# A change to a kernel

A Trainium2 kernel in Tile for eight cores. Each change is traced through the code before it is run; then its result is given, and at the end why.

## The inputs

From the reference program:

~~~python
D_MODEL = 1024
BATCH = 1
SEQ = 128
DEPTH = 1
DEC_BATCH = 1
DEC_SEQ = 1024
PAST_LEN = 128
GRID_W = 64
N_HEADS = 8
N_KV_HEADS = 2
HEAD_DIM = 128
GROUP = N_HEADS // N_KV_HEADS
ATTN_WIDTH = N_HEADS * HEAD_DIM
KV_WIDTH = N_KV_HEADS * HEAD_DIM
POOL_WINDOWS = (2, 4, 8, 16)
N_POOL_GROUPS = 4
POOL_GROUP_DIM = 128
POOL_WIDTH = N_POOL_GROUPS * POOL_GROUP_DIM
IN_WIDTH = ATTN_WIDTH + 2 * KV_WIDTH + POOL_WIDTH + 2 * D_MODEL
SPLITS = (ATTN_WIDTH, ATTN_WIDTH + KV_WIDTH, ATTN_WIDTH + 2 * KV_WIDTH,
          ATTN_WIDTH + 2 * KV_WIDTH + POOL_WIDTH, ATTN_WIDTH + 2 * KV_WIDTH + POOL_WIDTH + D_MODEL)
D_FF = 2816
N_MOD = 9
ROPE_THETA = 10000.0
Q_BLOCK = 128
LN_EPS = 1e-6
RMS_EPS = 1e-6
ALPHA = (2.0 * DEPTH) ** 0.25
BETA = (8.0 * DEPTH) ** -0.25
kernel_name = "hybrid_flow_prefix_gqa_pool_macaron"
~~~

The reference program's inputs, by name, type and shape, before any split over the cores:

~~~text
x_prompt: bfloat16 [1, 128, 1024]
x_sample: bfloat16 [1, 1024, 1024]
cache_k: bfloat16 [1, 1, 128, 2, 128]
cache_v: bfloat16 [1, 1, 128, 2, 128]
c: bfloat16 [1, 1024]
c_ctx: bfloat16 [1024]
w_mod: bfloat16 [1, 1024, 9216]
b_mod: bfloat16 [1, 9216]
ln_g: bfloat16 [1, 3, 1024]
ln_b: bfloat16 [1, 3, 1024]
ffn1_w1: bfloat16 [1, 1024, 5632]
ffn1_w2: bfloat16 [1, 2816, 1024]
w_in: bfloat16 [1, 1024, 4096]
q_norm_g: bfloat16 [1, 128]
k_norm_g: bfloat16 [1, 128]
pool_w: bfloat16 [1, 4, 128, 128]
pool_scale: bfloat16 [1, 512]
w_up_attn: bfloat16 [1, 1024, 1024]
w_up_pool: bfloat16 [1, 512, 1024]
w_out: bfloat16 [1, 1024, 1024]
ffn2_w1: bfloat16 [1, 1024, 5632]
ffn2_w2: bfloat16 [1, 2816, 1024]
~~~

## The kernel

This version passes the check below. Parts that the changes do not touch are left out, as marked.

~~~python
import numpy as np
from contextlib import ExitStack
import concourse.bass as bass
from concourse import libnrt, mybir
from concourse.masks import make_identity
BF = mybir.dt.bfloat16
F32 = mybir.dt.float32
ALU = mybir.AluOpType
ACTF = mybir.ActivationFunctionType
AX = mybir.AxisListType
ENG = mybir.EngineType
GROUPS = [list(range(8))]
ALPHA = 2.0**0.25
P = 128
KB = 8
T = 144
DFF = 2816
HF = DFF // 2
SCALE = 128.0**-0.5
W_POOL = (2, 4, 8, 16)
PADW = 176
PAY_K, PAY_KP, PAY_V, PAY_VP, PAY_E = 0, 256, 288, 544, 576
PAY = 704
# ... lines 24 to 32 left out
def _tables():
    t = np.arange(1024)
    inv = 10000.0 ** (-np.arange(32, dtype=np.float64) / 32)
    ang = np.concatenate([(t // 64)[:, None] * inv, (t % 64)[:, None] * inv], -1).T
    cos = np.concatenate([np.cos(ang), np.cos(ang)], 0)
    sin = np.concatenate([-np.sin(ang), np.sin(ang)], 0)
    rope = np.zeros((8, P, 256), np.float32)
    for r in range(8):
        rope[r, :, :128] = cos[:, r * 128 : (r + 1) * 128]
        rope[r, :, 128:] = sin[:, r * 128 : (r + 1) * 128]
    cnt = np.ones((8, P, 4, T), np.float32)
    for g, w in enumerate(W_POOL):
        for n, off, per in ((1024, 0, 128), (128, 128, 16)):
            s = np.arange(n)
# ... lines 47 to 59 stand in the diff
    with ExitStack() as st:
        sb = st.enter_context(tc.tile_pool(name="sb", bufs=1))
        wp = st.enter_context(tc.tile_pool(name="wp", bufs=WBUFS))
# ... lines 63 to 69 stand in the diff
            return ps2.tile([P, 1024], F32, name=name, tag="s2")
        w1v = [ins[n][0].rearrange("(k p) c -> p k c", p=P) for n in ("ffn1_w1", "ffn2_w1")]
        w2v = [ins[n][0].rearrange("(k p) c -> p k c", p=P) for n in ("ffn1_w2", "ffn2_w2")]
        winv = ins["w_in"][0].rearrange("(k p) c -> p k c", p=P)
        wua = ins["w_up_attn"][0].rearrange("(k p) c -> p k c", p=P)
# ... lines 75 to 89 left out
        for c0 in (1024, 1280, 1536, 1792, 0, 256, 512, 768, *range(2048, 4096, 256)):
            spec(("in", c0), lambda c0=c0: winv[:, :, c0 : c0 + 256], KB, 256)
        for j in range(2):
            spec(("up", j), lambda j=j: wup[:, :, j * 512 : (j + 1) * 512], 4, 512)
        for j in range(4):
            spec(("ua", j), lambda j=j: wua[:, :, j * 256 : (j + 1) * 256], KB, 256)
# ... lines 96 to 102 stand in the diff
            while len(tiles) < min(len(specs), i + WBUFS):
                n = len(tiles)
                if n in hooks:
                    hooks[n]()
# ... lines 107 to 112 stand in the diff
                    )
# ... lines 114 to 155 stand in the diff
        ACT.activation(silf[:], b[:].rearrange("p (s k) -> p s k", s=2), ACTF.Silu)
        sil4 = sb.tile([P, KB, 4], BF, name="sil4")
# ... lines 158 to 163 stand in the diff
        m1h = sb.tile([4, 256], BF, name="m1h")
        m1l = sb.tile([4, 256], BF, name="m1l")
        m1e = sb.tile([8, 8, 256], BF, name="m1e", tag="m1e")
        b = bank()
        for k in range(KB):
# ... lines 169 to 174 stand in the diff
            cc.wait_inc(cc.sems[0], inc, acquire=[m1e[:]])
        wm2 = sb.tile([P, KB, 896], BF, name="wm2", tag="kvall")
        def load_wm2():
            SP.dma_start(out=wm2[:], in_=wm[:, :, bass.ds(2048 + pid_sp * 896, 896)])
        hooks[6] = load_wm2
        W((0, "a", 0))
        xT = sb.tile([P, 2, KB, T], BF, name="xT", tag="xT")
        for w in range(2):
            b = ps.tile([P, KB, P], BF, name="xtp", tag="bk")
            for k in range(KB):
                PE.transpose(b[:, k, :], xs[:, w, k * 128 : (k + 1) * 128], ident[:])
            DVE.tensor_copy(xT[:, w, :, 0:128], b[:])
        b = ps.tile([P, KB, 32], BF, name="xpp", tag="bk")
        for k in range(KB):
# ... lines 189 to 203 stand in the diff
        for r in range(8):
            for u in range(2):
                j = 2 * r + u
                PE.matmul(b[:, 2 * j : 2 * j + 2], m1e[:, r, u * 128 : (u + 1) * 128], sel[:], start=True, stop=True)
        DVE.tensor_tensor(
            mod[:, 0:16, :],
            b[:, 0:32].rearrange("p (j s) -> p j s", s=2),
            bmT[:, 0:16].unsqueeze(2).to_broadcast([P, 16, 2]),
            ALU.add,
        )
        one_sc = sb.tile([P, KB, 2], F32, name="one_sc")
        DVE.tensor_scalar(one_sc[:], modv(1), 1.0, None, ALU.add)
# ... lines 216 to 222 stand in the diff
        GB = sb.tile([P, 2, 2, KB, 2], F32, name="GB")
        ares = sb.tile([P, 2, 2, KB], F32, name="ares")
        def mod2_send():
            b = bank()
# ... lines 227 to 229 left out
            bv = b[:, 0:28].rearrange("p (j s) -> p j s", s=4)
# ... lines 231 to 273 left out
        class LN:
# ... lines 275 to 279 left out
            def block(self, d, acc):
                i = self.i
                for s, (a, b_) in enumerate(((0, 128), (128, 144))):
                    DVE.scalar_tensor_tensor(
                        self.r[:, d, a:b_], acc[:, a:b_], gate[:, i, d, s : s + 1], self.xres[:, d, a:b_], ALU.mult, ALU.add
                    )
                ACT.activation(self.rq[:, d, 1, :], self.r[:, d, :], ACTF.Square)
                POOL.tensor_copy(self.rq[:, d, 0, :], self.r[:, d, :])
            def stat(self, d):
                if self.st is None:
                    self.st = bank("st")
# ... lines 291 to 297 stand in the diff
                ACT.activation(m2[:], mu, ACTF.Square)
                var = tmp.tile([P, T], F32, name="var")
                DVE.tensor_tensor(var[:], st_[:, T : 2 * T], m2[:], ALU.subtract)
                DVE.tensor_scalar(var[:], var[:], 0.0, None, ALU.max)
                rstd = tmp.tile([P, T], F32, name="rstd")
                ACT.activation(rstd[:], var[:], ACTF.Ln, bias=eps[:])
                ACT.activation(rstd[:], rstd[:], ACTF.Exp, scale=-0.5)
                DVE.tensor_tensor(r[:], r[:], mu.unsqueeze(1).to_broadcast([P, KB, T]), ALU.subtract)
                for d0 in range(0, KB, 2):
# ... lines 307 to 321 stand in the diff
        def ffn_tail(i, g, ln):
            po = sb.tile([P, KB, T], BF, name="po", tag="po")
            pi = sb.tile([P, KB, T], BF, name="pi", tag="pi")
            w2t = [W((i, "w2", j)) for j in range(6)]
            def mm(dst, d, seg, first, last):
                for k in range(11):
                    PE.matmul(
# ... lines 329 to 333 left out
                        skip_group_check=True,
                    )
            with tc.collective(replica_groups=GROUPS, alternate_barrier_sems=True, shared_outs=[pi[:]], sems=2) as cc:
                for q in range(4):
# ... lines 338 to 345 left out
                    if q % 2:
                        h = slice(2 * q - 2, 2 * q + 2)
                        pair_send(cc, [(q // 2, pi[:, h, :].rearrange("p d t -> p (d t)"), po[:, h, :].rearrange("p d t -> p (d t)"))])
                accs = [big("acc"), big("acc")]
                acc = [accs[d // 4][:, ((d % 4) // 2) * 512 + (d % 2) * T :][:, 0:T] for d in range(KB)]
                cc.wait_inc(cc.sems[0], 16, acquire=[pi[:, 0:4, :]], expected_ns=3000)
# ... lines 352 to 446 stand in the diff
            b = bank()
            for u in range(2):
                proj(wt, u * 128, b[:, u * T : (u + 1) * T])
            bv = b[:, 0 : 2 * T].rearrange("p (u t) -> p u t", u=2)
# ... lines 451 to 494 stand in the diff
            if r == 8:
                return cvv[:, kv * 128 : (kv + 1) * 128]
            return kvall[:, 1 + r, PAY_V + kv * 128 : PAY_V + (kv + 1) * 128]
        mxc = sb.tile([P, 8], F32, name="mxc")
        def cache_scores(kv):
# ... lines 500 to 504 left out
        oT = sb.tile([P, 8, T], BF, name="oT")
        state = {}
        def scores(hd):
            kv, hq = divmod(hd, 4)
# ... lines 509 to 515 stand in the diff
                PE.matmul(b[:, r * 128 : (r + 1) * 128], qT[:, hd, 0:128], kslice(kv, r), start=True, stop=True)
# ... lines 517 to 576 stand in the diff
            state["ppb", kv] = ppb
        def prompt_t(kv):
            bt = ps.tile([P, 64], BF, name="ppt", tag="bk")
            PE.transpose(bt[:], state["ppb", kv][:], ident[0:64, 0:64])
            ppT = tmp.tile([P, 64], BF, name="ppT")
            DVE.tensor_copy(ppT[:], bt[:])
            state["ppT", kv] = ppT
# ... lines 584 to 590 stand in the diff
            for s, (lo, hi) in enumerate(((0, 136), (144, 168))):
                left = kvall[:, bass.ds(pid_pool, 1), PAY_E:PAY].rearrange("p o (g s e) -> p (o g) s e", g=4, s=2)
                POOL.tensor_copy(pinb[:, :, lo : lo + 8], left[:, :, s, 8:16])
                right = kvall[:, bass.ds(pid_pool + 2, 1), PAY_E:PAY].rearrange("p o (g s e) -> p (o g) s e", g=4, s=2)
                POOL.tensor_copy(pinb[:, :, hi : hi + 8], right[:, :, s, 0:8])
# ... lines 596 to 613 left out
            POOL.tensor_tensor(plb[:, :, 128:144], pl[:, :, 128:144], pinb[:, :, 152:168], ALU.subtract)
        def pool_mm():
            for g0 in range(0, 4, 2):
                b = bank("pw")
                for u in range(2):
# ... lines 619 to 653 stand in the diff
            b = bank("u")
# ... lines 655 to 665 stand in the diff
            b = bank("u")
            for k in range(KB):
                PE.matmul(b[:, 0:T], W(("ua", m // 2))[:, k, (m % 2) * 128 : (m % 2 + 1) * 128], oT[:, k, :], start=k == 0, stop=k == KB - 1)
            ua = tmp.tile([P, T], F32, name="ua")
            DVE.scalar_tensor_tensor(ua[:], th[:, m, :], 1.0, b[:, 0:T], ALU.add, ALU.mult)
            DVE.tensor_tensor(mg[:, m, :], ua[:], upt[:, m, :], ALU.add)
        ln = LN(1, xres2)
        for d in range(KB):
            b = bank("wo")
            for k in range(KB):
                PE.matmul(b[:, 0:T], W(("wo", d // 2))[:, k, (d % 2) * 128 : (d % 2 + 1) * 128], mg[:, k, :], start=k == 0, stop=k == KB - 1)
            ln.block(d, b[:, 0:T])
            if d >= 2:
# ... lines 679 to 687 stand in the diff
            cc.wait_inc(cc.sems[0], 16, acquire=[hx[:, 1]], expected_ns=3000)
        xres3 = sb.tile([P, KB, T], F32, name="xres3", tag="xres")
# ... lines 690 to 697 stand in the diff
        for m in range(4):
            w1_block(1, m // 2, m % 2, g, hx, (1,), None)
        for m in range(4, 11):
            w1_block(1, m // 2, m % 2, g, hx, (0, 1), None)
        prefetch(ACTF.Ln)
        ln = LN(2, xres3)
        ffn_tail(1, g, ln)
# ... lines 705 to 711 stand in the diff
        b2 = ps.tile([16, 1024], BF, name="ypt", tag="bk")
        for d in range(KB):
            PE.transpose(b[:, d * 128 : (d + 1) * 128], y[:, d, 0:128], ident[:])
            PE.transpose(b2[:, d * 128 : (d + 1) * 128], y[:, d, 128:144], ident[:])
        ACT.copy(yp[:], b2[:])
        DVE.tensor_copy(ys[:], b[:])
        with tc.collective(replica_groups=GROUPS, alternate_barrier_sems=True, shared_outs=[yall[:], ypall[:]], sems=2) as cc:
            for arm in tc.SwitchCoreId([ENG.Pool], n=512):
                rank = arm.logical % 8
                phys = int(arm) % 128
                if rank == 0:
                    cc.wait_entry_barrier(synchronizes=[ypall[:], yall[:]])
                    cc.wait_inc(cc.sems[0], 80, acquire=[ypall[:]], expected_ns=3000)
                    cc.wait_inc(cc.sems[1], 80, acquire=[yall[:]], expected_ns=3000)
                    continue
                root = libnrt.logical_to_physical_core_id(arm.logical - rank, arm.node_id_4, trn_type="TRN2")
# ... lines 728 to 734 stand in the diff
~~~

## The check

Each version is built for the chip and then run in the instruction-level simulator with its race detector on. The run must end, and the outputs must be finite and agree with the reference within bounds. A version can fail by a data race, a semaphore race, a deadlock, NaN or inf, wrong values, a read of memory that it has not written, or a refusal by the build. The simulator fills memory that was never written with NaN and refuses most reads of bytes that still belong to an earlier tile. Tile gives a tile its slot at its first write; tiles of one tag take their slots in the order in which the code first writes them, while other ready work may be reordered; a deadlock over slots is found when the kernel is built.

## Change 1, to the kernel above

~~~diff
--- before.py
+++ after.py
@@ -47,13 +47,15 @@
             c = np.clip(s - w // 2 + w, 0, n) - np.clip(s - w // 2, 0, n)
             for r in range(8):
                 cnt[r, :, g, off : off + per] = 1.0 / c[r * per : (r + 1) * per]
-    return rope, cnt.reshape(8, P, 4 * T)
+    ropek = np.concatenate([np.transpose(rope[:, :, :128], (0, 2, 1)), np.transpose(rope[:, :, 128:], (0, 2, 1))], 2)
+    return np.concatenate([rope, ropek, cnt.reshape(8, P, 4 * T)], 2)
 def kernel(tc, ins, outs):
     nc = tc.nc
     PE, DVE, ACT, POOL, SP = nc.tensor, nc.vector, nc.scalar, nc.gpsimd, nc.sync
-    rope_np, cnt_np = _tables()
-    rope_d = nc.inline_tensor(rope_np, name="rope_tab")
-    cnt_d = nc.inline_tensor(cnt_np, name="cnt_tab")
+    tab_np = _tables()
+    tab_d = nc.inline_tensor(tab_np, name="tab")
+    NTAB = tab_np.shape[2]
+    pid_act = ACT.partition_id()
     pid_sp = SP.partition_id()
     pid_pool = POOL.partition_id()
     par = pid_sp & 1
@@ -63,7 +65,7 @@
         tmp = st.enter_context(tc.tile_pool(name="tmp", bufs=2))
         ps = st.enter_context(tc.tile_pool(name="ps", bufs=4, space=bass.MemoryType.PSUM))
         ps2 = st.enter_context(tc.tile_pool(name="ps2", bufs=2, space=bass.MemoryType.PSUM))
-        st.enter_context(tc.manual_schedule(engines={ENG.PE, ENG.SP}))
+        st.enter_context(tc.manual_schedule(engines={ENG.PE, ENG.SP, ENG.Activation, ENG.DVE}))
         def bank(name="bk"):
             return ps.tile([P, 512], F32, name=name, tag="bk")
         def big(name="s2"):
@@ -96,7 +98,7 @@
         for j in range(4):
             spec(("wo", j), lambda j=j: wov[:, :, j * 256 : (j + 1) * 256], KB, 256)
         ffn_specs(1)
-        hooks = {}
+        hooks, gates_on = {}, {}
         loads = []
         def W(key):
             i = keys[key]
@@ -107,6 +109,10 @@
                 src, a, b = specs[n]
                 t = wp.tile([P, a, b], BF, name="wt", tag="w")
                 ins_ = SP.dma_start(out=t[:], in_=src())
+                if n in gates_on:
+                    tc.add_manual_dep(
+                        ins_.ins, gates_on[n], mybir.DependencyInfo(mybir.DependencyClass.Sync, mybir.DependencyReason.DATA)
+                    )
                 if n >= 3:
                     tc.add_manual_dep(
                         ins_.ins, loads[n - 3], mybir.DependencyInfo(mybir.DependencyClass.Sync, mybir.DependencyReason.DATA)
@@ -114,42 +120,34 @@
                 loads.append(ins_.ins.name)
                 tiles.append(t)
             return tiles[i]
+        eps = sb.tile([P, 1], F32, name="eps")
+        DVE.memset(eps[:], 1e-6)
+        dummy = sb.tile([P, 1], F32, name="dummy")
+        def prefetch(f):
+            ACT.activation(dummy[:], eps[:], f)
         crow = sb.tile([16, P], BF, name="crow")
-        SP.dma_start(out=crow[0:8, :], in_=ins["c"][0, :].rearrange("(k p) -> k p", p=P))
-        SP.dma_start(out=crow[8:16, :], in_=ins["c_ctx"][:].rearrange("(k p) -> k p", p=P))
+        ACT.dma_start(out=crow[0:8, :], in_=ins["c"][0, :].rearrange("(k p) -> k p", p=P))
+        ACT.dma_start(out=crow[8:16, :], in_=ins["c_ctx"][:].rearrange("(k p) -> k p", p=P))
+        prefetch(ACTF.Silu)
         wm = ins["w_mod"][0].rearrange("(k p) c -> p k c", p=P)
-        wm1 = sb.tile([P, KB, 256], BF, name="wm1")
+        wm1 = sb.tile([P, KB, 256], BF, name="wm1", tag="po2")
         SP.dma_start(out=wm1[:], in_=wm[:, :, bass.ds(pid_sp * 256, 256)])
-        xs = sb.tile([P, 2, 1024], BF, name="xs")
+        xs = sb.tile([P, 2, 1024], BF, name="xs", tag="xs")
         SP.dma_start(out=xs[:, 0, :], in_=ins["x_sample"][0, bass.ds(par * 128, 128)])
         SP.dma_start(out=xs[:, 1, :], in_=ins["x_sample"][0, bass.ds(((pid_sp + 1) & 1) * 128, 128)])
-        xp = sb.tile([32, 1024], BF, name="xp")
+        xp = sb.tile([32, 1024], BF, name="xp", tag="xp")
         SP.dma_start(out=xp[0:16, :], in_=ins["x_prompt"][0, bass.ds(par * 16, 16)])
         SP.dma_start(out=xp[16:32, :], in_=ins["x_prompt"][0, bass.ds(((pid_sp + 1) & 1) * 16, 16)])
         vrow = sb.tile([P, P], BF, name="vrow")
-        ACT.dma_start(out=vrow[0:72, :], in_=ins["b_mod"][0].rearrange("(k p) -> k p", p=P))
-        ACT.dma_start(out=vrow[72:96, :], in_=ins["ln_g"][0].rearrange("i (k p) -> (i k) p", p=P))
-        ACT.dma_start(out=vrow[96:120, :], in_=ins["ln_b"][0].rearrange("i (k p) -> (i k) p", p=P))
-        ACT.dma_start(out=vrow[120:124, :], in_=ins["pool_scale"][0].rearrange("(k p) -> k p", p=P))
-        ACT.dma_start(out=vrow[124:125, :], in_=ins["q_norm_g"][0].unsqueeze(0))
-        ACT.dma_start(out=vrow[125:126, :], in_=ins["k_norm_g"][0].unsqueeze(0))
         ident = sb.tile([P, P], BF, name="ident")
         make_identity(nc, ident[:])
         ones_m = sb.tile([P, P], BF, name="ones_m")
         DVE.memset(ones_m[:], 1.0 / 1024)
         ones_h = sb.tile([P, P], BF, name="ones_h")
         DVE.memset(ones_h[:], 1.0 / 128)
-        eps = sb.tile([P, 1], F32, name="eps")
-        DVE.memset(eps[:], 1e-6)
-        dummy = sb.tile([P, 1], F32, name="dummy")
-        def prefetch(f):
-            ACT.activation(dummy[:], eps[:], f)
-        prefetch(ACTF.Silu)
         seld = nc.inline_tensor(np.tile(np.eye(2, dtype=np.float32), (4, 1)), name="sel_tab")
         self_ = sb.tile([8, 2], F32, name="self")
-        ACT.dma_start(out=self_[:], in_=seld[:])
         sel = sb.tile([8, 2], BF, name="sel")
-        DVE.tensor_copy(sel[:], self_[:])
         b = ps.tile([P, 16], BF, name="cT", tag="bk")
         PE.transpose(b[:], crow[:], ident[0:16, 0:16])
         silf = sb.tile([P, 2, KB], F32, name="silf")
@@ -158,6 +156,15 @@
         silv = silf[:].rearrange("p s k -> p k s")
         DVE.tensor_copy(sil4[:, :, 0:2], silv)
         DVE.tensor_tensor(sil4[:, :, 2:4], silv, sil4[:, :, 0:2], ALU.subtract)
+        ACT.dma_start(out=vrow[0:72, :], in_=ins["b_mod"][0].rearrange("(k p) -> k p", p=P))
+        ACT.dma_start(out=self_[:], in_=seld[:])
+        ACT.dma_start(out=vrow[72:96, :], in_=ins["ln_g"][0].rearrange("i (k p) -> (i k) p", p=P))
+        ACT.dma_start(out=vrow[96:120, :], in_=ins["ln_b"][0].rearrange("i (k p) -> (i k) p", p=P))
+        ACT.dma_start(out=vrow[120:124, :], in_=ins["pool_scale"][0].rearrange("(k p) -> k p", p=P))
+        ACT.dma_start(out=vrow[124:125, :], in_=ins["q_norm_g"][0].unsqueeze(0))
+        ACT.dma_start(out=vrow[125:126, 0:64], in_=ins["q_norm_g"][0, 64:128].unsqueeze(0))
+        ACT.dma_start(out=vrow[125:126, 64:128], in_=ins["q_norm_g"][0, 0:64].unsqueeze(0))
+        ACT.dma_start(out=vrow[126:127, :], in_=ins["k_norm_g"][0].unsqueeze(0))
         mod = sb.tile([P, 72, 2], F32, name="mod")
         def modv(i):
             return mod[:, 8 * i : 8 * i + 8, :]
@@ -169,6 +176,7 @@
             PE.matmul(b[0:4, 0:256], sil4[:, k, :], wm1[:, k, :], start=k == 0, stop=k == KB - 1)
         DVE.tensor_copy(m1h[:], b[0:4, 0:256])
         m1_last = DVE.tensor_tensor(m1l[:], b[0:4, 0:256], m1h[:], ALU.subtract)
+        gates_on[2] = m1_last.ins.name
         with tc.collective(replica_groups=GROUPS, alternate_barrier_sems=True, shared_outs=[m1e[:]], sems=1) as cc:
             inc = cc.remote_dma_broadcast_einops(m1e[0:4], m1h[:], remote_sem=cc.sems[0], repeat="R p f -> S p R f")
             inc += cc.remote_dma_broadcast_einops(m1e[4:8], m1l[:], remote_sem=cc.sems[0], repeat="R p f -> S p R f")
@@ -189,15 +197,16 @@
             PE.transpose(b[:, k, :], xp[:, k * 128 : (k + 1) * 128], ident[0:32, 0:32])
         for w in range(2):
             DVE.tensor_copy(xT[:, w, :, 128:144], b[:, :, w * 16 : w * 16 + 16])
-        vT = sb.tile([P, 126], F32, name="vT")
+        DVE.tensor_copy(sel[:], self_[:])
+        vT = sb.tile([P, 127], F32, name="vT")
         b = ps.tile([P, P], BF, name="vtp", tag="bk")
-        PE.transpose(b[:, 0:126], vrow[0:126, :], ident[0:126, 0:126])
-        DVE.tensor_copy(vT[:], b[:, 0:126])
+        PE.transpose(b[:, 0:127], vrow[0:127, :], ident[0:127, 0:127])
+        DVE.tensor_copy(vT[:], b[:, 0:127])
         bmT = vT[:, 0:72]
         lng = lambda i: vT[:, 72 + 8 * i : 80 + 8 * i]
         lnb = lambda i: vT[:, 96 + 8 * i : 104 + 8 * i]
         pscf = vT[:, 120:124]
-        ngf = vT[:, 124:126]
+        qg, qgs, kg = vT[:, 124:125], vT[:, 125:126], vT[:, 126:127]
         xres = sb.tile([P, KB, T], F32, name="xres", tag="xres")
         POOL.tensor_scalar(xres[:], xT[:, 0], ALPHA, None, ALU.mult)
         b = bank()
@@ -216,7 +225,7 @@
         hx = sb.tile([P, 2, KB, T], BF, name="hx", tag="hx")
         for k in range(KB):
             DVE.tensor_scalar(hx[:, :, k, 0:128], xT[:, :, k, 0:128], one_sc[:, k, 0:1], modv(0)[:, k, 0:1], ALU.mult, ALU.add)
-            POOL.tensor_scalar(hx[:, :, k, 128:T], xT[:, :, k, 128:T], one_sc[:, k, 1:2], modv(0)[:, k, 1:2], ALU.mult, ALU.add)
+            ACT.activation(hx[:, :, k, 128:T], xT[:, :, k, 128:T], ACTF.Identity, bias=modv(0)[:, k, 1:2], scale=one_sc[:, k, 1:2])
         m2m = sb.tile([P, 7, 2], F32, name="m2m")
         m2e = sb.tile([P, 8, 14], F32, name="m2e")
         gate = sb.tile([P, 3, KB, 2], F32, name="gate")
@@ -291,7 +300,7 @@
                 PE.matmul(
                     self.st[:, 0 : 2 * T], ones_m[:], self.rq[:, d].rearrange("p s t -> p (s t)"), start=d == 0, stop=d == KB - 1
                 )
-            def finish(self):
+            def finish(self, out=None):
                 st_, r = self.st, self.r
                 mu = st_[:, 0:T]
                 m2 = tmp.tile([P, T], F32, name="m2")
@@ -307,15 +316,20 @@
                     DVE.tensor_tensor(
                         r[:, d0 : d0 + 2, :], r[:, d0 : d0 + 2, :], rstd[:].unsqueeze(1).to_broadcast([P, 2, T]), ALU.mult
                     )
+                    if out is None:
+                        continue
+                    for d in (d0, d0 + 1):
+                        g_, b_ = GB[:, self.i, 0, d, 0:1], GB[:, self.i, 1, d, 0:1]
+                        if d % 2 == 0:
+                            ACT.activation(out[:, d, 0:128], r[:, d, 0:128], ACTF.Identity, bias=b_, scale=g_)
+                        else:
+                            DVE.tensor_scalar(out[:, d, 0:128], r[:, d, 0:128], g_, b_, ALU.mult, ALU.add)
+                if out is not None:
+                    pt = tmp.tile([P, KB, 16], F32, name="pt")
+                    gv, bv = (GB[:, self.i, s, :, 1:2].to_broadcast([P, KB, 16]) for s in range(2))
+                    DVE.tensor_tensor(pt[:], r[:, :, 128:T], gv, ALU.mult)
+                    DVE.tensor_tensor(out[:, :, 128:T], pt[:], bv, ALU.add)
                 return r
-        def affine_mod(n, i, out):
-            for d in range(KB):
-                ACT.activation(
-                    out[:, d, 0:128], n[:, d, 0:128], ACTF.Identity, bias=GB[:, i, 1, d, 0:1], scale=GB[:, i, 0, d, 0:1]
-                )
-                POOL.tensor_scalar(
-                    out[:, d, 128:T], n[:, d, 128:T], GB[:, i, 0, d, 1:2], GB[:, i, 1, d, 1:2], ALU.mult, ALU.add
-                )
         def affine_res(n, i, out):
             for d in range(KB):
                 POOL.tensor_scalar(out[:, d, :], n[:, d, :], ares[:, i, 0, d : d + 1], ares[:, i, 1, d : d + 1], ALU.mult, ALU.add)
@@ -352,95 +366,119 @@
                 cc.wait_inc(cc.sems[1], 16, acquire=[pi[:, 4:8, :]], expected_ns=3000)
             def own(d):
                 mm(acc[d], d, 0, d % 2 == 0, False)
-            def add(d):
-                PE.matmul(acc[d], ident[:], pi[:, d, :], start=False, stop=True, skip_group_check=True)
+            def add2(d):
+                for e in (d, d + 1):
+                    PE.matmul(acc[e], ident[:], pi[:, e, :], start=False, stop=True, skip_group_check=True)
                 ln.block(d, acc[d])
+                ln.block(d + 1, acc[d + 1])
             for d in range(4):
                 own(d)
-            for d in range(4, 8):
-                add(d - 4)
-                own(d)
-            for d in range(4, 8):
-                add(d)
-                ln.stat(d - 4)
-            for d in range(4, 8):
+            own(4)
+            add2(0)
+            own(5)
+            own(6)
+            add2(2)
+            ln.stat(0)
+            ln.stat(1)
+            own(7)
+            add2(4)
+            add2(6)
+            for d in range(2, 8):
                 ln.stat(d)
+        tab = sb.tile([P, NTAB], F32, name="tab")
+        kgr = sb.tile([P, P], BF, name="kgr")
+        pw = sb.tile([P, 4, P], BF, name="pw")
+        ck = sb.tile([P, 256], BF, name="ck")
+        cvv = sb.tile([P, 256], BF, name="cvv")
+        ropeq = sb.tile([P, 256], F32, name="ropeq")
+        ropek = sb.tile([P, 256], F32, name="ropek")
+        cnt = tab[:, 512:].rearrange("p (g t) -> p g t", g=4)
+        def aux_loads():
+            ACT.dma_start(out=tab[:], in_=tab_d[bass.ds(pid_act, 1)].rearrange("o p f -> (o p) f"))
+            ACT.dma_start(out=kgr[:], in_=ins["k_norm_g"][0:1, :].to_broadcast([P, P]))
+            ACT.dma_start(out=pw[:], in_=ins["pool_w"][0].rearrange("g c d -> c g d"))
+            ACT.dma_start(out=ck[:], in_=ins["cache_k"][0, 0].rearrange("t h d -> t (h d)"))
+            ACT.dma_start(out=cvv[:], in_=ins["cache_v"][0, 0].rearrange("t h d -> t (h d)"))
+        def aux_tables():
+            DVE.tensor_scalar(ropeq[:, 0:128], tab[:, 0:128], qg, None, ALU.mult)
+            DVE.tensor_scalar(ropeq[:, 128:256], tab[:, 128:256], qgs, None, ALU.mult)
+            DVE.tensor_tensor(ropek[:, 0:128], tab[:, 256:384], kgr[:], ALU.mult)
+            DVE.tensor_tensor(ropek[:, 128:192], tab[:, 384:448], kgr[:, 64:128], ALU.mult)
+            DVE.tensor_tensor(ropek[:, 192:256], tab[:, 448:512], kgr[:, 0:64], ALU.mult)
         g = sb.tile([P, 11, 2, T], BF, name="g", tag="g")
         for m in range(11):
             w1_block(0, m // 2, m % 2, g, hx, (0, 1), None)
-            if m == 5:
+            if m == 0:
+                aux_loads()
+            if m == 4:
                 mod2_send()
+            if m == 8:
+                aux_tables()
         mod2_recv()
         prefetch(ACTF.Ln)
         ln = LN(0, xres)
         ffn_tail(0, g, ln)
-        n1 = ln.finish()
         h2 = sb.tile([P, KB, T], BF, name="h2", tag="h2")
-        affine_mod(n1, 0, h2)
+        n1 = ln.finish(h2)
+        prefetch(ACTF.Sqrt)
         xres2 = sb.tile([P, KB, T], F32, name="xres2", tag="xres2")
-        affine_res(n1, 0, xres2)
-        rope = sb.tile([P, 256], F32, name="rope")
-        ACT.dma_start(out=rope[:], in_=rope_d[bass.ds(ACT.partition_id(), 1)].rearrange("o p f -> (o p) f"))
-        cnt = sb.tile([P, 4, T], F32, name="cnt")
-        ACT.dma_start(
-            out=cnt[:].rearrange("p g t -> p (g t)"), in_=cnt_d[bass.ds(ACT.partition_id(), 1)].rearrange("o p f -> (o p) f")
-        )
-        pw = sb.tile([P, 4, P], BF, name="pw")
-        ACT.dma_start(out=pw[:], in_=ins["pool_w"][0].rearrange("g c d -> c g d"))
-        ck = sb.tile([P, 256], BF, name="ck")
-        ACT.dma_start(out=ck[:], in_=ins["cache_k"][0, 0].rearrange("t h d -> t (h d)"))
-        cvv = sb.tile([P, 256], BF, name="cvv")
-        ACT.dma_start(out=cvv[:], in_=ins["cache_v"][0, 0].rearrange("t h d -> t (h d)"))
         def proj(wt, c0, dst):
             for k in range(KB):
                 PE.matmul(dst, wt[:, k, c0 : c0 + 128], h2[:, k, :], start=k == 0, stop=k == KB - 1)
         pay = sb.tile([P, PAY], BF, name="pay")
         kvall = sb.tile([P, 10, PAY], BF, name="kvall", tag="kvall")
-        POOL.memset(kvall[:, 0, :], 0.0)
-        POOL.memset(kvall[:, 9, :], 0.0)
-        def head_norm(b, nh, which, out):
-            w = nh * T
-            sq = tmp.tile([P, 2 * T], BF, name="hsq")
-            ACT.activation(sq[:, 0:w], b[:, 0:w], ACTF.Square)
-            def rest():
-                ss = bank("ss")
-                PE.matmul(ss[:, 0:w], ones_h[:], sq[:, 0:w], start=True, stop=True)
-                rs = tmp.tile([P, 2 * T], F32, name="hrs")
-                ACT.activation(rs[:, 0:w], ss[:, 0:w], ACTF.Ln, bias=eps[:])
-                ACT.activation(rs[:, 0:w], rs[:, 0:w], ACTF.Exp, scale=-0.5)
-                DVE.scalar_tensor_tensor(
-                    out.rearrange("p h t -> p (h t)"), b[:, 0:w], ngf[:, which : which + 1], rs[:, 0:w], ALU.mult, ALU.mult
-                )
-            return rest
-        cosb = rope[:, 0:128].unsqueeze(1).to_broadcast([P, 2, 128])
-        sinb = rope[:, 128:256].unsqueeze(1).to_broadcast([P, 2, 128])
-        def do_rope(qn, out):
-            sw = tmp.tile([P, 2, 128], F32, name="rsw")
-            ACT.copy(sw[0:64], qn[64:128, :, 0:128])
-            ACT.copy(sw[64:128], qn[0:64, :, 0:128])
-            c_ = tmp.tile([P, 2, 128], F32, name="rc")
-            POOL.tensor_tensor(c_[:], qn[:, :, 0:128], cosb, ALU.mult)
-            DVE.tensor_tensor(sw[:], sw[:], sinb, ALU.mult)
-            DVE.tensor_tensor(out, c_[:], sw[:], ALU.add)
-        wk = W(("in", 1024))
-        bk_ = bank()
+        POOL.memset(kvall[:, 0, PAY_E:PAY], 0.0)
+        POOL.memset(kvall[:, 9, PAY_E:PAY], 0.0)
+        wk, wv = W(("in", 1024)), W(("in", 1280))
+        bkv = bank("kv")
+        for k in range(KB):
+            PE.matmul(bkv[:, 0:256], h2[:, k, 0:128], wk[:, k, :], start=k == 0, stop=k == KB - 1)
+        kps = bkv[:, 0:256].rearrange("p (h d) -> p h d", h=2)
+        junk = sb.tile([P, P], BF, name="junk")
+        kss = sb.tile([P, 2], F32, name="kss")
+        krs = sb.tile([P, 2], F32, name="krs")
         for hh in range(2):
-            proj(wk, hh * 128, bk_[:, hh * T : (hh + 1) * T])
-        kn = sb.tile([P, 2, T], F32, name="kn")
-        rest_k = head_norm(bk_, 2, 1, kn[:])
-        wv = W(("in", 1280))
-        b = bank()
+            ACT.activation(junk[:], kps[:, hh], ACTF.Square, accum_out=kss[:, hh : hh + 1])
+        t1 = sb.tile([P, 2, P], F32, name="t1")
+        t2 = sb.tile([P, 2, P], F32, name="t2")
+        DVE.tensor_tensor(t1[:], kps, ropek[:, 0:128].unsqueeze(1).to_broadcast([P, 2, P]), ALU.mult)
+        DVE.tensor_scalar(kss[:], kss[:], 1.0 / 128, 1e-6, ALU.mult, ALU.add)
+        DVE.reciprocal(kss[:], kss[:])
+        ACT.activation(krs[:], kss[:], ACTF.Sqrt)
+        for a_, o_ in ((0, 64), (64, 0)):
+            DVE.tensor_tensor(
+                t2[:, :, a_ : a_ + 64],
+                kps[:, :, o_ : o_ + 64],
+                ropek[:, 128 + a_ : 192 + a_].unsqueeze(1).to_broadcast([P, 2, 64]),
+                ALU.mult,
+            )
+        DVE.tensor_tensor(t1[:], t1[:], t2[:], ALU.add)
+        kb = sb.tile([P, 2, P], BF, name="kb")
+        for hh in range(2):
+            DVE.tensor_scalar(kb[:, hh], t1[:, hh], krs[:, hh : hh + 1], None, ALU.mult)
+        bp = bank("kvp")
+        for i, wt in enumerate((wk, wv)):
+            for hh in range(2):
+                c0 = (2 * i + hh) * 16
+                for k in range(KB):
+                    PE.matmul(bp[:, c0 : c0 + 16], wt[:, k, hh * 128 : (hh + 1) * 128], h2[:, k, 128:144], start=k == 0, stop=k == KB - 1)
+        sqk = sb.tile([P, 32], BF, name="sqk")
+        ACT.activation(sqk[:], bp[:, 0:32], ACTF.Square)
         for k in range(KB):
-            PE.matmul(b[:, 0:256], h2[:, k, 0:128], wv[:, k, :], start=k == 0, stop=k == KB - 1)
-        rest_k()
-        do_rope(kn[:], pay[:, PAY_K : PAY_K + 256].rearrange("p (h t) -> p h t", h=2))
-        POOL.tensor_copy(pay[:, PAY_KP : PAY_KP + 32].rearrange("p (h t) -> p h t", h=2), kn[:, :, 128:144])
-        DVE.tensor_copy(pay[:, PAY_V : PAY_V + 256], b[:, 0:256])
-        b = bank()
+            PE.matmul(bkv[:, 256:512], h2[:, k, 0:128], wv[:, k, :], start=k == 0, stop=k == KB - 1)
+        bt = ps.tile([P, 2, P], BF, name="kt", tag="bk")
         for hh in range(2):
-            for k in range(KB):
-                PE.matmul(b[:, hh * 16 : hh * 16 + 16], wv[:, k, hh * 128 : (hh + 1) * 128], h2[:, k, 128:144], start=k == 0, stop=k == KB - 1)
-        DVE.tensor_copy(pay[:, PAY_VP : PAY_VP + 32], b[:, 0:32])
+            PE.transpose(bt[:, hh, :], kb[:, hh], ident[:])
+        bs = bank("kss")
+        PE.matmul(bs[:, 0:32], ones_h[:], sqk[:], start=True, stop=True)
+        DVE.tensor_copy(pay[:, PAY_K : PAY_K + 256], bt[:].rearrange("p h d -> p (h d)"))
+        ACT.copy(pay[:, PAY_V : PAY_V + 256], bkv[:, 256:512])
+        pms = sb.tile([P, 32], F32, name="pms")
+        DVE.tensor_scalar(pms[:], bs[:, 0:32], 1e-6, None, ALU.add)
+        DVE.reciprocal(pms[:], pms[:])
+        ACT.activation(pms[:], pms[:], ACTF.Sqrt)
+        DVE.tensor_copy(pay[:, PAY_VP : PAY_VP + 32], bp[:, 32:64])
+        DVE.scalar_tensor_tensor(pay[:, PAY_KP : PAY_KP + 32], bp[:, 0:32], kg, pms[:], ALU.mult, ALU.mult)
         pinb = sb.tile([P, 4, PADW], F32, name="pinb")
         for g0 in range(0, 4, 2):
             wt = W(("in", 1536 + g0 * 128))
@@ -451,44 +489,64 @@
             ACT.copy(pinb[:, g0 : g0 + 2, 8:136], bv[:, :, 0:128])
             DVE.tensor_copy(pinb[:, g0 : g0 + 2, 152:168], bv[:, :, 128:144])
         pe_v = pay[:, PAY_E:PAY].rearrange("p (g s e) -> p g s e", g=4, s=2)
-        POOL.tensor_copy(pe_v[:, :, 0, 0:8], pinb[:, :, 8:16])
-        POOL.tensor_copy(pe_v[:, :, 0, 8:16], pinb[:, :, 128:136])
-        POOL.tensor_copy(pe_v[:, :, 1, :], pinb[:, :, 152:168])
+        DVE.tensor_copy(pe_v[:, :, 0, 0:8], pinb[:, :, 8:16])
+        DVE.tensor_copy(pe_v[:, :, 0, 8:16], pinb[:, :, 128:136])
+        DVE.tensor_copy(pe_v[:, :, 1, :], pinb[:, :, 152:168])
         with tc.collective(replica_groups=GROUPS, alternate_barrier_sems=True, shared_outs=[kvall[:, 1:9, :]], sems=1) as cc:
             inc = cc.remote_dma_broadcast_einops(kvall[:, 1:9, :], pay[:], remote_sem=cc.sems[0], repeat="R p f -> S p R f")
             cc.wait_inc(cc.sems[0], inc, acquire=[kvall[:, 1:9, :]])
+        affine_res(n1, 0, xres2)
         qT = sb.tile([P, 8, T], BF, name="qT")
-        pend = None
-        def q_fin(j, rest, qn):
-            rest()
-            do_rope(qn[:], qT[:, 2 * j : 2 * j + 2, 0:128])
-            POOL.tensor_copy(qT[:, 2 * j : 2 * j + 2, 128:144], qn[:, :, 128:144])
+        sqq = sb.tile([P, 8, T], BF, name="sqq", tag="po")
+        cosb = ropeq[:, 0:128].unsqueeze(1).to_broadcast([P, 2, 128])
+        sinb = ropeq[:, 128:256].unsqueeze(1).to_broadcast([P, 2, 128])
         for j in range(4):
             wt = W(("in", j * 256))
             b = bank()
             for u in range(2):
                 proj(wt, u * 128, b[:, u * T : (u + 1) * T])
-            qn = tmp.tile([P, 2, T], F32, name="qn")
-            rest = head_norm(b, 2, 0, qn[:])
-            if pend:
-                q_fin(*pend)
-            pend = (j, rest, qn)
+            bv = b[:, 0 : 2 * T].rearrange("p (h t) -> p h t", h=2)
+            sw = tmp.tile([P, 2, 128], F32, name="rsw")
+            ACT.copy(sw[0:64], bv[64:128, :, 0:128])
+            ACT.copy(sw[64:128], bv[0:64, :, 0:128])
+            ACT.activation(sqq[:, 2 * j : 2 * j + 2, :], bv, ACTF.Square)
+            c_ = tmp.tile([P, 2, 128], F32, name="rc")
+            DVE.tensor_tensor(c_[:], bv[:, :, 0:128], cosb, ALU.mult)
+            DVE.tensor_scalar(qT[:, 2 * j : 2 * j + 2, 128:144], bv[:, :, 128:144], qg, None, ALU.mult)
+            DVE.tensor_tensor(sw[:], sw[:], sinb, ALU.mult)
+            DVE.tensor_tensor(qT[:, 2 * j : 2 * j + 2, 0:128], c_[:], sw[:], ALU.add)
         th = sb.tile([P, 16, T], BF, name="th", tag="g")
+        gpend = []
+        def gates_act():
+            while gpend:
+                j, b = gpend.pop(0)
+                ACT.activation(th[:, 2 * j : 2 * j + 2, :].rearrange("p u t -> p (u t)"), b[:, 0 : 2 * T], ACTF.Tanh, scale=0.5)
         def gates(j):
             wt = W(("in", 2048 + j * 256))
             b = bank()
             for u in range(2):
                 proj(wt, u * 128, b[:, u * T : (u + 1) * T])
-            ACT.activation(th[:, 2 * j : 2 * j + 2, :].rearrange("p u t -> p (u t)"), b[:, 0 : 2 * T], ACTF.Tanh, scale=0.5)
+            gpend.append((j, b))
         gates(0)
-        q_fin(*pend)
-        for j in range(1, 4):
-            gates(j)
+        bss = bank("ssq")
+        for hd in range(8):
+            PE.matmul(bss[:, hd : hd + 1], sqq[:, hd, 0:128], ones_h[:, 0:1], start=True, stop=True)
+        for kv in range(2):
+            PE.matmul(bss[0:64, 8 + kv : 9 + kv], sqq[:, kv * 4 : kv * 4 + 4, 128:144], ones_h[:, 0:1], start=True, stop=True)
+        rsc = sb.tile([P, 10], F32, name="rsc")
+        nrsc = sb.tile([P, 10], F32, name="nrsc")
+        for p0, c0, c1 in ((P, 0, 8), (64, 8, 10)):
+            DVE.tensor_scalar(rsc[0:p0, c0:c1], bss[0:p0, c0:c1], 1e-6, None, ALU.add)
+            DVE.reciprocal(rsc[0:p0, c0:c1], rsc[0:p0, c0:c1])
+            ACT.activation(rsc[0:p0, c0:c1], rsc[0:p0, c0:c1], ACTF.Sqrt, scale=1.0 / 128)
+            DVE.tensor_scalar(nrsc[0:p0, c0:c1], rsc[0:p0, c0:c1], -1.0, None, ALU.mult)
         ckT = sb.tile([P, 2, P], BF, name="ckT")
         b = ps.tile([P, 2, P], BF, name="ckp", tag="bk")
         for hh in range(2):
             PE.transpose(b[:, hh, :], ck[:, hh * 128 : (hh + 1) * 128], ident[:])
         DVE.tensor_copy(ckT[:], b[:])
+        gates(1)
+        gates_act()
         def kslice(kv, r):
             return kvall[:, 1 + r, PAY_K + kv * 128 : PAY_K + (kv + 1) * 128]
         def vslice(kv, r):
@@ -509,7 +567,6 @@
             if hq == 0:
                 state["sc"] = cache_scores(kv)
                 state["pT", kv] = sb.tile([P, 9, 4, P], BF, name="pT", tag="pT")
-                state["ptc", kv] = None
             sc = state["sc"]
             b = big("s")
             for r in range(8):
@@ -517,60 +574,60 @@
             mx = tmp.tile([P, 1], F32, name="mx")
             DVE.tensor_reduce(mx[:], b[:], AX.X, ALU.max)
             nmx = tmp.tile([P, 1], F32, name="nmx")
-            DVE.tensor_scalar(nmx[:], mx[:], mxc[:, hd : hd + 1], -SCALE, ALU.max, ALU.mult)
+            DVE.tensor_scalar(nmx[:], mx[:], mxc[:, hd : hd + 1], nrsc[:, hd : hd + 1], ALU.max, ALU.mult)
             pr = tmp.tile([P, 1152], BF, name="pr")
             sm = tmp.tile([P, 2], F32, name="sm")
-            ACT.activation(pr[:, 0:1024], b[:], ACTF.Exp, bias=nmx[:], scale=SCALE, accum_out=sm[:, 0:1])
-            ACT.activation(
-                pr[:, 1024:1152], sc[:, hq * 128 : (hq + 1) * 128], ACTF.Exp, bias=nmx[:], scale=SCALE, accum_out=sm[:, 1:2]
-            )
+            sc_ = rsc[:, hd : hd + 1]
+            ACT.activation(pr[:, 0:1024], b[:], ACTF.Exp, bias=nmx[:], scale=sc_, accum_out=sm[:, 0:1])
+            ACT.activation(pr[:, 1024:1152], sc[:, hq * 128 : (hq + 1) * 128], ACTF.Exp, bias=nmx[:], scale=sc_, accum_out=sm[:, 1:2])
+            state["pr", hd] = pr, sm
+        def normalise(hd):
+            pr, sm = state["pr", hd]
             rsm = tmp.tile([P, 1], F32, name="rsm")
             DVE.tensor_tensor(rsm[:], sm[:, 0:1], sm[:, 1:2], ALU.add)
             DVE.reciprocal(rsm[:], rsm[:])
             DVE.tensor_scalar(pr[:], pr[:], rsm[:], None, ALU.mult)
-            state["pr", hd] = pr
         def transposes(hd):
             kv, hq = divmod(hd, 4)
-            pT, pr = state["pT", kv], state["pr", hd]
+            pT, pr = state["pT", kv], state["pr", hd][0]
             b = ps.tile([P, 8, P], BF, name="ptp", tag="bk")
             for r in range(8):
                 PE.transpose(b[:, r, :], pr[:, r * 128 : (r + 1) * 128], ident[:])
             b2 = ps.tile([P, P], BF, name="ptp2", tag="bk")
             PE.transpose(b2[:], pr[:, 1024:1152], ident[:])
-            if hd % 2:
-                ACT.copy(pT[:, 0:8, hq, :], b[:])
-            else:
-                DVE.tensor_copy(pT[:, 0:8, hq, :], b[:])
-            DVE.tensor_copy(pT[:, 8, hq, :], b2[:])
+            DVE.tensor_copy(pT[:, 0:8, hq, :], b[:])
+            ACT.copy(pT[:, 8, hq, :], b2[:])
         def pv(kv):
             pT = state["pT", kv]
             b = bank("o")
             for r in range(9):
                 PE.matmul(b[:], vslice(kv, r), pT[:, r].rearrange("p h q -> p (h q)"), start=r == 0, stop=r == 8)
-            DVE.tensor_copy(oT[:, kv * 4 : kv * 4 + 4, 0:128], b[:].rearrange("p (h q) -> p h q", h=4))
+            ACT.copy(oT[:, kv * 4 : kv * 4 + 4, 0:128], b[:].rearrange("p (h q) -> p h q", h=4))
         kvp = sb.tile([P, 4, P], BF, name="kvp")
         kpT = sb.tile([P, 4, P], BF, name="kpT")
-        def prompt_kv():
+        def prompt_gather():
             for i in range(4):
                 off = (PAY_KP if i < 2 else PAY_VP) + (i % 2) * 16
                 POOL.tensor_copy(kpT[:, i, :].rearrange("p (r t) -> p r t", r=8), kvall[:, 1:9, off : off + 16])
+        def prompt_kv():
             b = ps.tile([P, 4, P], BF, name="kvpp", tag="bk")
             for i in range(4):
                 PE.transpose(b[:, i, :], kpT[:, i, :], ident[:])
             DVE.tensor_copy(kvp[:], b[:])
-            ACT.dma_start(out=outs[2][0, 0].rearrange("t h d -> t (h d)"), in_=kvp[:, 0:2, :].rearrange("p h d -> p (h d)"))
-            ACT.dma_start(out=outs[3][0, 0].rearrange("t h d -> t (h d)"), in_=kvp[:, 2:4, :].rearrange("p h d -> p (h d)"))
+            SP.dma_start(out=outs[2][0, 0].rearrange("t h d -> t (h d)"), in_=kvp[:, 0:2, :].rearrange("p h d -> p (h d)"))
+            SP.dma_start(out=outs[3][0, 0].rearrange("t h d -> t (h d)"), in_=kvp[:, 2:4, :].rearrange("p h d -> p (h d)"))
         def prompt_scores(kv):
-            qp = tmp.tile([P, 4, 16], BF, name="qp")
-            POOL.tensor_copy(qp[:], qT[:, kv * 4 : kv * 4 + 4, 128:144])
             b = bank("sp")
-            PE.matmul(b[0:64, 0:128], qp[:].rearrange("p h t -> p (h t)"), kpT[:, kv, :], start=True, stop=True)
+            PE.matmul(b[0:64, 0:128], qT[:, kv * 4 : kv * 4 + 4, 128:144], kpT[:, kv, :], start=True, stop=True)
             nm = tmp.tile([64, 1], F32, name="nmp")
             DVE.tensor_reduce(nm[:], b[0:64, 0:128], AX.X, ALU.max)
-            DVE.tensor_scalar(nm[:], nm[:], -SCALE, None, ALU.mult)
+            DVE.tensor_scalar(nm[:], nm[:], nrsc[0:64, 8 + kv : 9 + kv], None, ALU.mult)
             pp = tmp.tile([64, P], F32, name="pp")
             sp_ = tmp.tile([64, 1], F32, name="sp_")
-            ACT.activation(pp[:], b[0:64, 0:128], ACTF.Exp, bias=nm[:], scale=SCALE, accum_out=sp_[:])
+            ACT.activation(pp[:], b[0:64, 0:128], ACTF.Exp, bias=nm[:], scale=rsc[0:64, 8 + kv : 9 + kv], accum_out=sp_[:])
+            state["pp", kv] = pp, sp_
+        def prompt_norm(kv):
+            pp, sp_ = state["pp", kv]
             DVE.reciprocal(sp_[:], sp_[:])
             ppb = tmp.tile([64, P], BF, name="ppb")
             DVE.tensor_scalar(ppb[:], pp[:], sp_[:], None, ALU.mult)
@@ -584,7 +641,7 @@
         def prompt_pv(kv):
             b = bank("op")
             PE.matmul(b[:, 0:64], kvp[:, 2 + kv, :], state["ppT", kv][:], start=True, stop=True)
-            DVE.tensor_copy(oT[:, kv * 4 : kv * 4 + 4, 128:144], b[:, 0:64].rearrange("p (h t) -> p h t", h=4))
+            ACT.copy(oT[:, kv * 4 : kv * 4 + 4, 128:144], b[:, 0:64].rearrange("p (h t) -> p h t", h=4))
         plo = sb.tile([P, 4, T], BF, name="plo")
         plb = sb.tile([P, 4, T], BF, name="plb")
         def pooling():
@@ -619,35 +676,6 @@
                     PE.matmul(b[:, u * T : (u + 1) * T], pw[:, g0 + u, :], plb[:, g0 + u, :], start=True, stop=True)
                 for u in range(2):
                     DVE.tensor_scalar(plo[:, g0 + u, :], b[:, u * T : (u + 1) * T], pscf[:, g0 + u : g0 + u + 1], None, ALU.mult)
-        scores(0)
-        gates(4)
-        scores(1)
-        transposes(0)
-        gates(5)
-        prompt_kv()
-        pooling()
-        scores(2)
-        transposes(1)
-        prompt_scores(0)
-        gates(6)
-        scores(3)
-        transposes(2)
-        prompt_scores(1)
-        gates(7)
-        scores(4)
-        transposes(3)
-        prompt_t(0)
-        prompt_t(1)
-        scores(5)
-        pv(0)
-        transposes(4)
-        prompt_pv(0)
-        prompt_pv(1)
-        scores(6)
-        pool_mm()
-        transposes(5)
-        scores(7)
-        transposes(6)
         mg = sb.tile([P, KB, T], BF, name="mg", tag="h2b")
         upt = sb.tile([P, KB, T], F32, name="upt", tag="r")
         def up_pool(m):
@@ -655,11 +683,59 @@
             for k in range(4):
                 PE.matmul(b[:, 0:T], W(("up", m // 4))[:, k, (m % 4) * 128 : (m % 4 + 1) * 128], plo[:, k, :], start=k == 0, stop=k == 3)
             DVE.scalar_tensor_tensor(upt[:, m, :], th[:, 8 + m, :], 1.0, b[:, 0:T], ALU.add, ALU.mult)
+        prompt_gather()
+        pooling()
+        scores(0)
+        gates(2)
+        scores(1)
+        gates_act()
+        gates(3)
+        normalise(0)
+        transposes(0)
+        scores(2)
+        gates_act()
+        gates(4)
+        normalise(1)
+        transposes(1)
+        scores(3)
+        gates_act()
+        prompt_kv()
+        gates(5)
+        normalise(2)
+        transposes(2)
+        prompt_scores(0)
+        scores(4)
+        gates_act()
+        gates(6)
+        normalise(3)
+        transposes(3)
+        prompt_norm(0)
+        prompt_scores(1)
+        scores(5)
+        gates_act()
+        gates(7)
+        prompt_norm(1)
+        pv(0)
+        normalise(4)
+        transposes(4)
+        prompt_t(0)
+        prompt_t(1)
+        scores(6)
+        gates_act()
+        pool_mm()
+        prompt_pv(0)
+        prompt_pv(1)
+        normalise(5)
+        transposes(5)
+        scores(7)
         for m in range(4):
             up_pool(m)
-        transposes(7)
+        normalise(6)
+        transposes(6)
         for m in range(4, 8):
             up_pool(m)
+        normalise(7)
+        transposes(7)
         pv(1)
         prefetch(ACTF.Ln)
         for m in range(KB):
@@ -679,9 +755,8 @@
                 ln.stat(d - 2)
         ln.stat(6)
         ln.stat(7)
-        n2 = ln.finish()
         hx = sb.tile([P, 2, KB, T], BF, name="hx", tag="hx")
-        affine_mod(n2, 1, hx[:, 0])
+        n2 = ln.finish(hx[:, 0])
         prefetch(ACTF.Silu)
         with tc.collective(replica_groups=GROUPS, alternate_barrier_sems=True, shared_outs=[hx[:, 1]], sems=1) as cc:
             pair_send(cc, [(0, hx[:, 1].rearrange("p k t -> p (k t)"), hx[:, 0].rearrange("p k t -> p (k t)"))])
@@ -690,8 +765,6 @@
         affine_res(n2, 1, xres3)
         yall = sb.tile([P, 8, 1024], BF, name="yall", tag="kvall")
         ypall = sb.tile([P, 1024], BF, name="ypall", tag="xs")
-        POOL.memset(yall[:, 1:8, :], 0.0)
-        POOL.memset(ypall[:], 0.0)
         g = sb.tile([P, 11, 2, T], BF, name="g", tag="g")
         for m in range(4):
             w1_block(1, m // 2, m % 2, g, hx, (0,), None)
@@ -705,7 +778,10 @@
         n3 = ln.finish()
         y = sb.tile([P, KB, T], BF, name="y", tag="h2")
         for d in range(KB):
-            ACT.activation(y[:, d, :], n3[:, d, :], ACTF.Identity, bias=lnb(2)[:, d : d + 1], scale=lng(2)[:, d : d + 1])
+            if d % 2 == 0:
+                ACT.activation(y[:, d, :], n3[:, d, :], ACTF.Identity, bias=lnb(2)[:, d : d + 1], scale=lng(2)[:, d : d + 1])
+            else:
+                DVE.tensor_scalar(y[:, d, :], n3[:, d, :], lng(2)[:, d : d + 1], lnb(2)[:, d : d + 1], ALU.mult, ALU.add)
         ys = sb.tile([P, 1024], BF, name="ys")
         yp = sb.tile([16, 1024], BF, name="yp")
         b = ps.tile([P, 1024], BF, name="yst", tag="bk")
@@ -728,7 +804,8 @@
                 mask = libnrt.get_dma_mask_from_physical(phys, root)
                 for s, dst, src in ((0, ypall[16 * rank : 16 * rank + 16, :], yp[:]), (1, yall[:, rank, :], ys[:])):
                     cc.remote_dma(dst, src, remote_sem=cc.sems[s], pid=root % 8, routing_id=arm.pa.rid, dma_engine_mask=mask)
-        ACT.dma_start(out=outs[1][0, 0:128], in_=ys[:])
-        ACT.dma_start(out=outs[0][0, 0:16], in_=yp[:])
-        ACT.dma_start(out=outs[0][0, 16:128], in_=ypall[16:128, :])
-        SP.dma_start(out=outs[1][0, 128:1024].rearrange("(r p) f -> p r f", p=P), in_=yall[:, 1:8, :])
+        with tc.If(pid_sp == 0):
+            SP.dma_start(out=outs[1][0, 0:128], in_=ys[:])
+            SP.dma_start(out=outs[0][0, 0:16], in_=yp[:])
+            SP.dma_start(out=outs[0][0, 16:128], in_=ypall[16:128, :])
+            SP.dma_start(out=outs[1][0, 128:1024].rearrange("(r p) f -> p r f", p=P), in_=yall[:, 1:8, :])
~~~

### Trace

1. Hunks in order.
- `_tables`: one table, rope | ropek | cnt, shape [8,128,1088]; new `pid_act`.
- `manual_schedule` now also fixes ACT and DVE order.
- `gates_on`: load 2 waits for `m1_last`.
- Setup: `eps`, `crow` and `vrow` DMAs move; `vrow` has 127 rows; `wm1` gets tag "po2".
- `hx` prompt columns go from POOL to ACT.
- `finish(out)` replaces `affine_mod`.
- `ffn_tail`: `add2` order over the `acc` banks.
- `aux_loads`/`aux_tables`; `mod2_send` at m == 4.
- K path token-major in `bkv`, with further banks `bp`, `kt`, `kss`; `kvall` memset narrowed.
- Q path: raw q, norm moved into `rsc`/`nrsc`; `sqq` on tag "po".
- Gates deferred through `gpend`; scores split from normalise; new order of calls.
- `prompt_gather` split off, prompt outputs by SP.
- Memsets of `yall`, `ypall` removed; output DMAs under `tc.If(pid_sp == 0)`.

2. Table. Rope is 256 columns, ropek 256, cnt 4*144 = 576, total 1088. `cnt = tab[:, 512:]` is 576 wide. `ropek` comes from 256:512: cos^T at 256:384, sin^T at 384:512. `aux_tables` reads exactly those. All are written by `aux_loads` after m = 0, before DVE at m = 8.

3. vrow. Rows 0:72, 72:96, 96:120, 120:124, 124, 125 in two halves, and 126 are all written. `PE.transpose(b[:, 0:127]...)` has an odd 2-byte count. The Trainium skill's PSUM page says such a transpose zeroes the half-word after the last element; that is column 127 of a 128-wide tile, and only 0:127 is read. Closed. `qgs` holds g with halves exchanged.

4. Startup queues. ACT issues the crow DMAs, then the Silu prefetch, which needs only `eps` from DVE. `silf` waits for PE, which waits for crow and ident. DVE copies `sel` after the DMA to `self_`, and the m1 consumer comes later. Load 2 waits for `m1_last`, which needs PE and `wm1`; `wm1` precedes it on SP. No cycle.

5. `add2` order. acc[d] sits in bank (d%4)//2 of accs[d//4]; d even has start. Order is own 0..4, add 0,1, own 5, own 6, add 2,3, stats 0,1, own 7, add 4..7. Does own(6) clear a live group? It starts in the second bank of accs[1]; 4 and 5 are in the first. own(5) follows own(4) without start, so its columns have clear bits and are overwritten. own(7) follows own(6). Each add follows both owns of its bank. Both waits for `pi` come before. stat(0) has start and the last is d = 7. Closed.

6. `finish(out)`. Even d on ACT, odd on DVE fill 0:128; `pt` fills 128:144 of all eight d. GB slices [P,8,1] broadcast to 16. `n1` stays alive for the later `affine_res`; `upt` on tag "r" is first written after that read in code, so its slot waits for it.

7. K numerics. kss = sum/128 + 1e-6, reciprocal, Sqrt gives 1/rms. t2[:, 0:64] = k[64:128] * sin[0:64] * g[64:128]; t2[:, 64:128] = k[0:64] * sin[64:128] * g[0:64]. That is the rope of g*k. The transpose gives [d, token], the layout `kslice` wants. Prompt: `ones_h` is 1/128, so `bs` is the mean; `pms` is 1/rms; `kg` is per d. `pay` is filled: 0:256, 256:288, 288:544, 544:576, 576:704.

8. Banks there. `bkv[:, 256:512]` opens with start in the bank holding `kps`. The PSUM page says first_mm clears bits, not data, and the K group is finished, so kps survives. ACT or DVE reading kps as PE writes the bank? Tile orders same-bank pairs of engines. Four tiles live: bkv, bp, kt, kss; the limit is four. Each DVE instruction here has at most one PSUM tensor input (`scalar_tensor_tensor` reads bp and SBUF `pms`).

9. Weight slots. `wk` is still read in `bp` after `W(("in", 1280))` has asked for a load that may reuse wk's slot. Does SP block for ever? The load waits for wk's release, which needs the PE matmuls of `bp`; those need wk, wv and h2, all earlier than that load. It ends.

10. Q numerics. c_ = q*cos*g; sw = q[swap]*sin*g[swap]. bss[:, hd] is the mean of q² for each query; rsc = sqrt(1/(128*(mean+eps))) = SCALE/rms. nmx = max(mx, mxc)*(-rsc), and Exp uses scale rsc. Since rsc > 0, the maximum is right. The prompt uses rows 0:64, columns 8 and 9, in order (h t), matching the lhsT `qT[:, kv*4:..., 128:144]`. That stationary operand has two free dims, 4 and 16, with partitions in dim 0; 64 output rows. The SBUF page allows later element steps. Unused bss[64:128, 8:10] is never read.

11. Live ps slots in the new order. `cache_scores` is left out; taking `sc` as one bank: gates(0), bss, ckp, gates(1) is 4 at most. Transposes(0): sc, gates 3, ptp, ptp2 = 4; gates(2) was released by the `gates_act` before. Transposes(1): sc, gates 4, two = 4. Transposes(2): gates 5 and two = 3. Transposes(3): sc1, gates 6, two = 4. pv(0): sc1, gates 7, o = 3; transposes(4): 4. Last: gates_act after scores(6) empties gates 7 before any up_pool reads `th[8+m]`. Every release precedes the need in code order, so the fixed queues have a valid order.

12. `tmp` and `pT`. pr has two slots: scores(2) writes after transposes(0) has read; scores(7) comes after transposes(5). sm is the same with normalise. pp, sp_, ppb, ppT have two of each, for two kv. pT of kv 1 is first written in transposes(4), after pv(0). Closed.

13. `sqq` on tag "po" has po's shape and lies between the two ffn tails; the sends of the first po come earlier in code order. SBUF growth (tab, ropeq, ropek, t1, t2) is near what leaves (kn, hsq, hrs, qn, qp); no full total can be formed.

14. kvall. Slots 0 and 9 have only PAY_E:PAY set. Reads of them are `left` and `right`, both PAY_E:PAY; kslice and vslice use 1..8 and the cache tile. The rest is never read.

15. Output. Without memsets, yall and ypall are written by remote DMA only on rank 0: yall[:, 1:8] and ypall rows 16:128. Reads are under `pid_sp == 0` and cover exactly those, after both `wait_inc`. Other cores read neither. Does the old kvall content overlap a remote write? `shared_outs` and `wait_entry_barrier(synchronizes=...)` cover the tiles, as with `pi`, which never had a memset. Previously other cores stored zeros for 128:1024, so the full result was core 0's alone.

16. SP stores of `kvp` in a fixed queue: they wait for DVE's copy, whose PE transposes precede; later weight loads wait behind them but no earlier PE step needs those. Closed.

17. No fault stands. The riskiest access is the read of `yall` and `ypall` without memset, closed by the `pid_sp == 0` guard and the two waits for 80. What remains is the builder's handling of the branch and of the two-dim stationary operand. The forecast is a pass.

Verdict before the run: it passes the check (chance of passing: 77 in 100).

### Result

The version was refused by the build.

~~~text
AssertionError: matmul: the stationary operand (lhsT) lowers to [[1152, 128], [144, 4], [1, 16]], which must be a [K, M] pattern with exactly one free dimension (got 3 dims including the partition dim); slice or rearrange lhsT so its free dims merge (the compiler back end: "RHS AP can only have one free dimension")
~~~

## Trying a fix

The message refuses a stationary operand with pattern [[1152, 128], [144, 4], [1, 16]]: 1152 = 8 * 144 is the partition row, 144 the step between four heads, 16 the prompt tokens. The heads stay 144 apart, so the two free dims cannot merge. `sqq[:, kv * 4 : kv * 4 + 4, 128:144]` in the `bss` loop is lhsT and is traced first; `prompt_scores` repeats the slip with `qT`, which has the same shape. Change 1 added the first and dropped the `qp` copy from the second. Step 10 accepted the form. The repair tried here supplies 64 adjacent columns. One matmul per head would start output rows at partition 16, so packed tiles are used: `qTp` is written directly, and `sqp` is copied once from `sqq`.

~~~diff
--- before.py
+++ after.py
@@ -498,4 +498,6 @@
         affine_res(n1, 0, xres2)
         qT = sb.tile([P, 8, T], BF, name="qT")
+        qTp = sb.tile([P, 8, 16], BF, name="qTp")
+        sqp = sb.tile([P, 8, 16], BF, name="sqp")
         sqq = sb.tile([P, 8, T], BF, name="sqq", tag="po")
         cosb = ropeq[:, 0:128].unsqueeze(1).to_broadcast([P, 2, 128])
@@ -513,7 +515,8 @@
             c_ = tmp.tile([P, 2, 128], F32, name="rc")
             DVE.tensor_tensor(c_[:], bv[:, :, 0:128], cosb, ALU.mult)
-            DVE.tensor_scalar(qT[:, 2 * j : 2 * j + 2, 128:144], bv[:, :, 128:144], qg, None, ALU.mult)
+            DVE.tensor_scalar(qTp[:, 2 * j : 2 * j + 2, :], bv[:, :, 128:144], qg, None, ALU.mult)
             DVE.tensor_tensor(sw[:], sw[:], sinb, ALU.mult)
             DVE.tensor_tensor(qT[:, 2 * j : 2 * j + 2, 0:128], c_[:], sw[:], ALU.add)
+        DVE.tensor_copy(sqp[:], sqq[:, :, 128:144])
         th = sb.tile([P, 16, T], BF, name="th", tag="g")
         gpend = []
@@ -533,5 +536,11 @@
             PE.matmul(bss[:, hd : hd + 1], sqq[:, hd, 0:128], ones_h[:, 0:1], start=True, stop=True)
         for kv in range(2):
-            PE.matmul(bss[0:64, 8 + kv : 9 + kv], sqq[:, kv * 4 : kv * 4 + 4, 128:144], ones_h[:, 0:1], start=True, stop=True)
+            PE.matmul(
+                bss[0:64, 8 + kv : 9 + kv],
+                sqp[:, kv * 4 : kv * 4 + 4, :].rearrange("p h t -> p (h t)"),
+                ones_h[:, 0:1],
+                start=True,
+                stop=True,
+            )
         rsc = sb.tile([P, 10], F32, name="rsc")
         nrsc = sb.tile([P, 10], F32, name="nrsc")
@@ -619,5 +628,11 @@
         def prompt_scores(kv):
             b = bank("sp")
-            PE.matmul(b[0:64, 0:128], qT[:, kv * 4 : kv * 4 + 4, 128:144], kpT[:, kv, :], start=True, stop=True)
+            PE.matmul(
+                b[0:64, 0:128],
+                qTp[:, kv * 4 : kv * 4 + 4, :].rearrange("p h t -> p (h t)"),
+                kpT[:, kv, :],
+                start=True,
+                stop=True,
+            )
             nm = tmp.tile([64, 1], F32, name="nmp")
             DVE.tensor_reduce(nm[:], b[0:64, 0:128], AX.X, ALU.max)
~~~

Both stationary operands become one run of 64 columns in (h t) order, so the refusal should go at both places. The copy to `sqp` follows all four Squares and precedes its matmuls in code order, so the fixed queues keep a valid order. The two tiles add 512 bytes per partition against an unknown SBUF total. Faults later in the build or in the run, such as the unset output tiles under `tc.If`, may have been hidden; these weigh most. Chance of passing: 66 in 100.

The patched version passed the check.

The run confirms that the build takes both packed operands and that the outputs agree with the reference; the patched version was not run on a chip. Neither of the two packings was tested alone. The patch cures the fault and keeps the change. It gives up the direct read of the prompt columns of `sqq` by adding one DVE copy after the four Squares. In the printed lines `qT[:, :, 128:144]` is now neither written nor read, so `qT` could likely be narrowed; `cache_scores` is left out.

## Why change 1 failed

The rule comes from the build's message: whatever the steps of its dims, the stationary operand of a matmul without `perf_mode=DoubleRow` must come down to the partition dim and one free dim. A slice that takes several adjacent columns from each of several heads does so only if the step between heads equals the number of columns taken from each.

Before the change both places kept to it. `prompt_scores` packed its heads into `qp` first. The sum of squares in `head_norm` had `ones_h[:]` as its stationary operand and the squares as the moving one.

On a chip. The build refuses this version, so no program exists and nothing reaches a chip.

The trace in hindsight. Step 10 went wrong. It took up the `qT` operand and closed it with "The SBUF page allows later element steps." That page of the Trainium skill tells how the steps of an operand address memory; from this it does not follow that the build takes two free dims in a stationary operand. The same step used the `bss` results but never tested the `sqq` operand that produces columns 8 and 9. Step 17 then named "the two-dim stationary operand" as part of what remains and still forecast a pass.

The diff printed the clue. The removed lines of `prompt_scores` copied the slice into `qp`, a `[P, 4, 16]` tile, and passed `qp[:].rearrange("p h t -> p (h t)")`. The one visible purpose of that staging copy was to make the stationary operand contiguous, so its removal called for a check of the operand's pattern.

To carry over. When a change drops a staging copy in front of a matmul, write out the [step, count] list of the new lhsT and check that its free dims merge into one. Do the same for every other new lhsT, whatever tile it is sliced from.
